# A change to a kernel

A Trainium2 kernel in raw Bass. Each change is traced through the code before it is run; then its result is given, and at the end why.

## The inputs

From the reference program:

~~~python
D_MODEL = 1024
BATCH = 1
SEQ = 512
DEPTH = 1
PLE_DIM = 256
HEAD_DIM = 64
D_CONF = 3 * D_MODEL // 8
D_SHORT = 3 * D_MODEL // 8
D_POOL = D_MODEL - D_CONF - D_SHORT
D_IN = 2 * D_CONF + 3 * D_SHORT + D_POOL
IN_SPLITS = tuple(int(v) for v in np.cumsum([D_CONF, D_CONF, D_SHORT, D_SHORT, D_SHORT]))
CONF_KERNEL = 31
SHORT_KERNEL = 3
POOL_WINDOWS = (2, 4, 8, 16)
N_POOL_GROUPS = len(POOL_WINDOWS)
POOL_GROUP = D_POOL // N_POOL_GROUPS
N_EXPERTS = 32
TOP_K = 4
D_EXPERT = D_MODEL
SWIGLU_LIMIT = 7.0
SWIGLU_ALPHA = 1.702
MOE_BLOCK = 128
LN_EPS = 1e-5
DEEPNORM_ALPHA = float((2 * DEPTH) ** 0.25)
DEEPNORM_BETA = float((8 * DEPTH) ** -0.25)
ATTN_WIDTH = D_MODEL // 2
ATTN_HEADS = 8
ATTN_HEAD_DIM = ATTN_WIDTH // ATTN_HEADS
DILATED_PAIRS = ((128, 1), (512, 4), (2048, 16))
ATTN_BLOCK = 128
ROPE_THETA = 10000.0
HGRN_WIDTH = D_MODEL - ATTN_WIDTH
HGRN_EXPAND = 128
HGRN_HEADS = HGRN_WIDTH // HGRN_EXPAND
HGRN_CHUNK = 16
NORM_EPS = 1e-6
def setup_inputs(seed=0):
    out = dict(first_inputs(seed))
    for name, value in second_inputs(seed + 1).items():
        if name != "x":
            out[name + "_2"] = value
    return out
def setup_inputs(seed=0):
    import zlib
    import numpy as np
    out = dict(_drawn_inputs(seed))
    spreads = {}
    factors = {'conv_a_b': 2.698,
     'ln_a_b': 3.908,
     'router_b': 2.71,
     'b_gate_up': 7.932,
     'b_down': 5.238,
     'norm1_w_2': 4.296,
     'hgrn_norm_w_2': 6.846,
     'norm2_w_2': 13.47,
     'final_norm_w_2': 7.444}
    for name, (base, spread) in spreads.items():
        noise = np.random.default_rng([zlib.crc32(name.encode()), seed]).standard_normal(out[name].shape)
        drawn = base * np.exp(spread * noise) if base else spread * noise
        out[name] = __import__('jax').numpy.asarray(drawn.astype(out[name].dtype))
    for name, factor in factors.items():
        out[name] = (out[name] * factor).astype(out[name].dtype)
    return out
~~~

## The kernel

This version passes the check below. Parts that the changes do not touch are left out, as marked.

~~~python
from contextlib import ExitStack
import numpy as np
import concourse.bass as bass
from concourse import mybir
ALU = mybir.AluOpType
ACT = mybir.ActivationFunctionType
AX = mybir.AxisListType
F32 = mybir.dt.float32
F32R = mybir.dt.float32r
I32 = mybir.dt.int32
U32 = mybir.dt.uint32
P = 128
S = 512
# ... lines 14 to 22 left out
E = 32
TOPK = 4
# ... lines 25 to 30 left out
CAP = 96
BLOCKS = (S * TOPK + E * (CAP - 1)) // CAP
TABLE = BLOCKS + 4
LEAST_BLOCKS = -(-S * TOPK // CAP)
MAX_PER_EXPERT = -(-S // CAP)
META = 64
NB_META = 57
META_T = META - 1
META_LAST = META - 2
CHUNKS = 2
ROUNDS = 3
GU_PIECES = 8
PIECES = 12
ORDER = [0, 1, 10, 11, 2, 3, 4, 5, 6, 7, 8, 9]
PLACE = [ORDER.index(i) for i in range(PIECES)]
# ... lines 46 to 66 left out
CH = 4096
# ... lines 68 to 83 left out
for _name, _n in (("conv_a_w", NC_T * CONV_A), ("conv_a_b", NC_T), ("ln_a_g", NC_T), ("ln_a_b", NC_T),
                  ("conv_b_w", NC_T * CONV_B), ("pool_scale", 2), ("ln1_g", KT), ("ln1_b", KT),
                  ("norm1", KT), ("norm2", KT), ("hg_norm", HG_HEADS), ("lb", 2 * HG_HEADS),
                  ("eps", 2), ("expert", 1)):
# ... lines 88 to 99 left out
    def wait(self, but=0):
        self.eng.wait_ge(self.sem, self.base + self.n - but)
def build(nc, a):
    ctx = ExitStack()
    with ctx:
# ... lines 105 to 109 left out
        with ExitStack() as alias:
            ring_r = [alias.enter_context(nc.sbuf_tensor(f"ring_r{n}", [P, w], F32R)) for n, w in enumerate(parts)]
# ... lines 112 to 124 left out
        meta = sb("meta", [1, META], I32)
        small = sb("small", [P, 128])
        bank = [ctx.enter_context(nc.psum_tensor(f"bank{i}", [P, 512], F32)) for i in range(8)]
# ... lines 128 to 131 left out
        def ring_at(at, n, of=None):
# ... lines 133 to 140 left out
        ones = cst[:, P:2 * P]
        before = cst[:, 2 * P:3 * P]
        xT = v(0, KT * S).rearrange("p (k t) -> p k t", k=KT)
        x_hi = ring_at(5 * CH, KT * S, ring_r).rearrange("p (k t) -> p k t", k=KT)
        x_lo = ring_at(4 * CH, KT * S, ring_r).rearrange("p (k t) -> p k t", k=KT)
# ... lines 146 to 158 left out
        AV, AG, CG, BV, BG, PL = [0, 2, 4], [1, 3, 5], [6, 8, 10], [7, 9, 11], [14, 15, 16], [12, 13]
# ... lines 160 to 186 left out
        bias_wide = v(12288, 4 * 512)
        bias_row = v(4096, 4 * 512)[CAP:CAP + 1, :]
# ... lines 189 to 198 left out
        raw_w = [ring_at(n * HW, HW) for n in range(PIECES)]
        w_lo = [ring_at(n * HW, HW, ring_r) for n in range(PIECES)]
# ... lines 201 to 252 left out
        on = c2[:, 2 * S:6 * S].rearrange("p (j c) -> p j c", j=TT)
# ... lines 254 to 277 left out
        names = """xT_in consts_in xtok_in start_in ln_rows_in late_in table_zeroed h_out scattered y_out z_ready z_evac
            pads_ready conv_ready sq_ready mean_ready var_ready std_ready ln_a_ready sgl_ready pool_in_ready
            pool_ready short_ready zhi_done zlo_done lgT_ready pool_out_ready mixT_ready mix_ready mix_evac v1_ready s1_ready hn_ready hT_done_a
            hT_done_v hnT_ready h_ready router_ready mask_ready pos_ready e_ready meta_ready dest_ready
            gm_ready gT_ready GT_ready bdn_parts pleg_ready plep_ready ple_parts ple_evac bdn_ready bdn_done idx_in sum_begun
            idx_kept tok_kept rows_in bias_in bias_spread seeded hi_done lo_done used gate_done
            sig_done act_ready xt_ready x_hi x_lo turned act_hi act_lo y_copied row_sel_ready sums_ready c2_in s2_ready x2_ready ss_ready
# ... lines 285 to 292 left out
        raw_in = [sem(f"raw_in{n}") for n in range(PIECES)]
# ... lines 294 to 305 left out
        def after(b, s):
            return b * PIECES + (s + 1)
# ... lines 308 to 323 left out
        def out_rows(eng, n):
            q = 2 - n
            eng.wait_ge(chunk_in[q], 16 * (PRE_SLOT.count(q) + len(range(q, HALVES, RING2)) + 1))
            return slot(q).rearrange("p (k c) -> p k c", k=KT)
        def bdn_bank(g):
            return bank[3] if g == 6 else bank[5 * (g % 2)]
        def xt_bank(b, q):
            return bank[6 + q] if isinstance(b, int) and b == 0 else bank[4 + q]
        def ffn_used(f):
            return 2 * f + 2 if f < FFN_T else 2 * FFN_T + (f - FFN_T) + 1
        block = ctx.enter_context(nc.Block())
        @block.sync
        def _(sp):
            x_rows = a["xT"].rearrange("p (k t) -> p k t", k=KT)
            sp.dma_start(xT[:, 0:2, :], x_rows[:, 0:2, :]).then_inc(s["start_in"], 16)
            sp.dma_start(slot(0)[:, 0:CH // 4], a["wd"][0, :, 0:CH // 4]).then_inc(s["start_in"], 16)
            sp.dma_start(xT[:, 2:KT, :], x_rows[:, 2:KT, :]).then_inc(s["xT_in"], 16)
            sp.dma_start(slot(0)[:, CH // 4:CH // 2], a["wd"][0, :, CH // 4:CH // 2]).then_inc(s["xT_in"], 16)
            sp.dma_start(slot(0)[:, CH // 2:CH], a["wd"][0, :, CH // 2:CH]).then_inc(chunk_in[0], 16)
            for n in range(1, PRE):
                if n == 2:
                    sp.wait_ge(s["consts_in"], 16 * 9)
                if n in pre_used:
                    sp.wait_ge(s[pre_used[n][0]], pre_used[n][1])
                sp.dma_start(slot(PRE_SLOT[n])[:, 0:chunk_cols(n)], a["wd"][n, :, 0:chunk_cols(n)])\
                  .then_inc(chunk_in[PRE_SLOT[n]], 16)
            sp.wait_ge(s["meta_ready"], 3)
            T = sp.value_load(meta[0:1, META_T:META_T + 1], min_val=LEAST_BLOCKS, max_val=BLOCKS)
# ... lines 352 to 360 stand in the diff
                    elif i == 6:
                        sp.wait_ge(s["plep_ready"], 2 * TT)
                    elif i == 7:
                        sp.wait_ge(s["bdn_ready"], 2 * TT)
                    elif i == 8:
# ... lines 366 to 371 stand in the diff
            sp.dma_start(rowvec[:, D:2 * D], a["rows"][3:4, :].broadcast_to([P, D])).then_inc(s["ln_rows_in"], 16)
            def more_loads(b):
                with sp.If(b[0] < T):
                    block_loads(b[0], False)
                    if b[1:]:
                        more_loads(b[1:])
            with sp.Fori(1, BLOCKS, ROUNDS) as b:
                more_loads([b + q for q in range(ROUNDS)])
            for n in range(HALVES):
                if n < RING2:
                    sp.wait_ge(s["used"], last * PIECES + (PLACE[2 * n + 1] + 1))
                else:
                    sp.wait_ge(s[post_used[n - RING2][0]], post_used[n - RING2][1])
                sp.dma_start(p_raw[n % RING2], a["wp"][n]).then_inc(chunk_in[n % RING2], 16)
                if n == 1:
                    sp.wait_ge(s["y_out"], last * 16)
                    for i in range(TT):
                        sp.dma_start(acc[:, i, :], sum_dram[i * P:(i + 1) * P, :]).then_inc(sum_in[i], 16)
                if n == 2:
                    sp.wait_ge(s["used"], last * PIECES + (PLACE[7] + 1))
                    sp.dma_start(token_row[0:CAP, :], a["tokens"].broadcast_to([CAP, S])).then_inc(s["late_in"], 16)
                    sp.dma_start(c2[:, S:4 * S], a["c2"]).then_inc(s["c2_in"], 16)
                    sp.dma_start(lmask, a["lmask"].rearrange("p (l s) -> p l s", l=8)).then_inc(s["c2_in"], 16)
            for n in range(2):
                sp.wait_ge(s["vt_ready"], 4 + 4 * n)
                sp.dma_start(slot(2 - n), a["wo"][n]).then_inc(chunk_in[2 - n], 16)
            for f in range(FFN_HALVES):
                if f == 0:
                    sp.wait_ge(s["vt_ready"], 8)
                elif f == 2:
                    sp.wait_ge(s["sc_done"], HEADS * TT)
                    sp.wait_ge(s["oT_ready"], TT)
                elif f >= FRAW:
# ... lines 405 to 418 left out
        def _(pool):
# ... lines 420 to 425 left out
            pool.dma_start(slot_dram.rearrange("(p n) o -> p (n o)", p=CAP).bitcast(I32), a["table0"]).then_inc(s["table_zeroed"], 16)
            pool.wait_ge(s["ln_rows_in"], 32)
            for i in range(TT):
                pool.wait_ge(s["hn_ready"], TT)
                pool.tensor_tensor(acc[:, i, :], hn[:, i, :], rowvec[:, 0:D], ALU.mult).then_inc(s["h_ready"], 1)
                pool.wait_ge(s["h_ready"], 2 * i + 1)
                pool.tensor_tensor(acc[:, i, :], acc[:, i, :], rowvec[:, D:2 * D], ALU.add).then_inc(s["h_ready"], 1)
                pool.wait_ge(s["h_ready"], 2 * i + 2)
                pool.dma_start(h_dram[i * P:(i + 1) * P, :], acc[:, i, :]).then_inc(s["h_out"], 16)
            pool.wait_ge(s["table_zeroed"], 16)
            pool.wait_ge(s["dest_ready"], 1)
            for i in range(TT):
                for k in range(TOPK):
                    c = i * TOPK + k
                    pool.indirect_dma_start(slot_dram, bass.IndirectOffsetOnAxis(ap=dest[:, c:c + 1], axis=0),
                                            pairs[:, 4 * c:4 * c + 4], None).then_inc(s["scattered"], 16)
            pool.wait_ge(s["scattered"], 16 * TT * TOPK)
            pool.dma_start(places_row, slot_dram.rearrange("(p n) o -> p (n o)", p=CAP)).then_inc(s["idx_in"], 16)
            pool.wait_ge(s["idx_in"], 16)
            pool.wait_ge(s["h_out"], 16 * TT)
            pool.wait_ge(s["meta_ready"], 3)
            T = pool.value_load(meta[0:1, META_T:META_T + 1], min_val=LEAST_BLOCKS, max_val=BLOCKS)
            def wait_counted(name, value):
                pool.wait_ge(s[name], value)
                pool.sem_inc(s["pool_waited"], 1)
            def gather(b):
                pool.tensor_copy(idx_tok[0:CAP, :], places[0:CAP, bass.ds(b, 1), 1]).then_inc(s["tok_kept"], 1)
                wait_counted("tok_kept", b + 1)
# ... lines 454 to 460 stand in the diff
                pool.partition_broadcast(bias_wide, bias_row).then_inc(s["bias_spread"], 1)
            def keep_rows(b):
                pool.tensor_copy(idx_row[0:CAP, :], places[0:CAP, bass.ds(b, 1), 0]).then_inc(s["idx_kept"], 1)
                pool.tensor_copy(gate_cur[0:CAP, :], places[0:CAP, bass.ds(b, 1), 2].bitcast(F32)).then_inc(s["idx_kept"], 1)
            def rows_out(b):
                wait_counted("y_copied", b * 2 + 2)
                wait_counted("idx_kept", b * 2 + 2)
                pool.indirect_dma_start(sum_dram, bass.IndirectOffsetOnAxis(ap=idx_row[0:CAP, :], axis=0),
                                        y_sb[0:CAP, :], None, bounds_check=S + CAP - 1, compute_op=ALU.add)\
# ... lines 470 to 479 stand in the diff
                keep_rows(b)
            gather(0)
            for i in range(TT):
                if i == TT - 1:
                    pool.wait_ge(s["pleg_ready"], 2 * TT)
                    step(pool.memset(spare_cols.bitcast(F32), 0.0))
                if i == 0:
                    wait_counted("rows_in", 16)
                    spread_bias(0, True)
                pool.wait_ge(s["bdn_done"], 2 * i + 2)
                pool.dma_start(sum_dram[i * P:(i + 1) * P, :], acc[:, i, :]).then_inc(s["sum_begun"], 16)
            block_pool(0, True)
            pool.wait_ge(s["sum_begun"], 16 * TT)
            def more_pool(b):
                with pool.If(b[0] < T):
                    block_pool(b[0], False)
                    if b[1:]:
                        more_pool(b[1:])
            with pool.Fori(1, BLOCKS, ROUNDS) as b:
                more_pool([b + q for q in range(ROUNDS)])
            def head_queries(h):
                lo = (h % 2) * DH
                other = DH - lo
                if h < 2:
                    pool.wait_ge(s["rot_done"], 1 if h == 0 else 8)
                    step(pool.memset(q_only[h][other:other + DH, :], 0.0))
                else:
                    pool.wait_ge(s["sc_ready"], TT * (h - 1))
# ... lines 508 to 511 left out
        def _(act):
# ... lines 513 to 522 left out
            def z_hi(c):
                chunk(act, c)
                act.activation(zw_hi[c], zw_raw[c], ACT.Copy).then_inc(s["zhi_done"], 1)
            act.wait_ge(s["xT_in"], 32)
            act.activation(x_hi[:, 0:KT // 2, :], xT[:, 0:KT // 2, :], ACT.Copy).then_inc(s["zhi_done"], 1)
            act.activation(x_hi[:, KT // 2:KT, :], xT[:, KT // 2:KT, :], ACT.Copy).then_inc(s["zhi_done"], 1)
            z_hi(1)
            for j in range(17):
# ... lines 531 to 534 left out
                act.activation(dst, bank[j % 4][:, :], ACT.Sigmoid if j in AG else ACT.Copy).then_inc(s["z_evac"], 1)
# ... lines 536 to 541 left out
            for rows in WO_ROWS:
                for n in range(2):
                    chunk(act, 5 + n)
                    act.activation(wo_hi[n][:, rows], wo_raw[n][:, rows], ACT.Copy).then_inc(s["zhi_done"], 1)
            def mix_hi(k):
                act.activation(mixT_hi[k], mixT[k], ACT.Copy).then_inc(s["zhi_done"], 1)
# ... lines 548 to 551 left out
            act.activation(rs_a, bank[5][:, :], ACT.Sqrt, bias=eps_ln, scale=1.0 / C_CONF).then_inc(s["std_ready"], 1)
            for i in range(2):
                act.wait_ge(s["pool_out_ready"], i + 1)
                act.activation(z[:, PL[i], :], bank[6 + i][:, :], ACT.Copy, scale=pcol("pool_scale", i))\
# ... lines 556 to 565 left out
            for i in range(TT):
                act.wait_ge(s["v1_ready"], i + 1)
                act.activation(rstd[:, i:i + 1], mva[:, i, 1:2], ACT.Sqrt, bias=eps_ln).then_inc(s["s1_ready"], 1)
# ... lines 569 to 571 left out
            for k in range(0, KT, 2):
                act.wait_ge(s["hnT_ready"], k + 1)
                act.activation(hT[:, k, :], bank[k][:, :], ACT.Identity, bias=pcol("ln1_b", k), scale=pcol("ln1_g", k))\
                   .then_inc(s["hT_done_a"], 1)
            act.wait_ge(s["router_ready"], 1)
            act.activation(lgT[0:E, :], bank[0][0:E, :], ACT.Copy).then_inc(s["lgT_ready"], 1)
            act.wait_ge(s["e_ready"], 1)
            act.activation(gate[:, :, :], gate[:, :, :], ACT.Exp).then_inc(s["e_ready"], 1)
            def split_hi(b, s_, first=False, end=None):
                landed(act, b, s_)
                if end is not None:
                    act.wait_ge(s["used"], after(end, PIECES + s_ - 4))
                elif not first or s_ >= 8:
                    act.wait_ge(s["used"], after(b, s_ - 4))
                elif s_ == 1:
                    act.wait_ge(s["plep_ready"], 2 * TT)
                    act.wait_ge(s["ple_evac"], 6)
                elif s_ == 4:
                    act.wait_ge(s["bdn_ready"], 2 * TT)
                elif s_ == 5:
                    act.wait_ge(s["ple_evac"], 2 * TT)
                elif s_ == 6:
                    act.wait_ge(s["used"], after(0, 1))
                elif s_ == 7:
                    act.wait_ge(s["used"], after(0, 4))
                act.activation(w_hi[pair(first, s_)], raw_w[ORDER[s_]], ACT.Copy)\
                   .then_inc(s["hi_done"], counted(first or end is not None, s_))
            def ple_gate(g):
                act.wait_ge(s["pleg_ready"], g + 1)
                if g >= 4:
                    act.wait_ge(s["ple_evac"], g - 3)
                act.activation(sgate[g % 4], bank[1 + g % 2][:, :], ACT.Sigmoid)
                act.wait_ge(s["plep_ready"], g + 1)
                act.activation(pproj[g % 4], bank[3 + g % 2][:, :], ACT.Copy).then_inc(s["ple_parts"], 1)
            act.wait_ge(s["h_ready"], 2 * TT)
            act.wait_ge(s["hnT_ready"], KT)
            def gathered_hi(b):
                act.wait_ge(s["xt_ready"], b + 1)
                for q in range(2):
# ... lines 611 to 620 stand in the diff
                if g == 2:
                    act.wait_ge(s["gT_ready"], 1)
                    act.activation(GT, bank[6][:, :], ACT.Copy).then_inc(s["GT_ready"], 1)
# ... lines 624 to 632 stand in the diff
                   .then_inc(s["sig_done"], 1)
            def turned_hi(b, c):
                act.wait_ge(s["turned"], b * CHUNKS + (c + 1))
# ... lines 636 to 657 stand in the diff
                for n in range(2):
                    act.activation(y_sb[0:CAP, n * 512:(n + 1) * 512], bank[6 + n][0:CAP, :], ACT.Copy,
                                   scale=gate_cur[0:CAP, :]).then_inc(s["y_copied"], 1)
            def first_chunk(b, first=False):
                sigmoids(b, 0)
                split_hi(b, 9, first)
# ... lines 664 to 670 stand in the diff
            for s_ in range(6, 9):
                split_hi(0, s_, True)
            first_chunk(0, True)
            def half_hi(h):
                half_in(act, h)
                act.activation(p_hi[h % RING2], p_raw[h % RING2], ACT.Copy).then_inc(s["fhi_done"], 1)
            def block_act(b):
# ... lines 678 to 685 stand in the diff
                seeds(b, 1)
                for s_ in range(4, 8):
                    split_hi(b, s_)
                outputs(b - 1)
                split_hi(b, 8)
                first_chunk(b)
            def rest_act(b):
                sigmoids(last, 1)
                split_hi(b, 2, end=last)
                turned_hi(last, 1)
                split_hi(b, 3, end=last)
                half_hi(0)
                half_hi(1)
                outputs(last)
            def more_act(b):
                with act.If(b[0] < T):
                    block_act(b[0])
                    if b[1:]:
                        more_act(b[1:])
            with act.Fori(1, BLOCKS + 1, ROUNDS) as b:
                with act.If(b <= T):
                    more_act([b + q for q in range(ROUNDS)])
                    with act.If(T < b + ROUNDS):
                        rest_act(T)
            def deviation(i):
                act.wait_ge(s["v1_ready"], TT + i + 1)
                act.activation(rstd[:, i:i + 1], mva[:, i, 1:2], ACT.Sqrt, bias=eps_ln).then_inc(s["s2_ready"], 1)
            def mean_square(i):
# ... lines 714 to 716 left out
                act.activation(rstd[:, 4 + i:5 + i], rstd[:, 4 + i:5 + i], ACT.Sqrt, bias=eps_rms, scale=1.0 / D)\
                   .then_inc(s["ss_ready"], 1)
            def normed(i):
                act.wait_ge(s["x2_ready"], X2_ROOT[i])
                act.activation(un[:, i, :], h2[:, i, :], ACT.Copy, scale=rstd[:, 4 + i:5 + i]).then_inc(s["un_ready"], 1)
# ... lines 722 to 731 left out
            for k in range(KT):
                act.wait_ge(s["unT_ready"], k + 1)
                act.activation(uT_hi[:, k, :], bank[k][:, :], ACT.Copy, scale=pcol("norm1", k)).then_inc(s["uT_done_a"], 1)
# ... lines 735 to 737 left out
            for j in range(20):
# ... lines 739 to 741 left out
                elif j < 8:
                    act.activation(hF[:, (j - 4) * S:(j - 3) * S], bank[j % 2][:, :], ACT.Sigmoid).then_inc(s["hsig_ready"], 1)
                elif j < 12:
                    act.activation(hG[:, j - 8, :], bank[j % 2][:, :], ACT.Sigmoid).then_inc(s["hsig_ready"], 1)
                else:
# ... lines 747 to 749 left out
                    act.activation(raw[:, m % 2, :], bank[j % 2][:, :], ACT.Copy).then_inc(s["p_evac"], 1)
# ... lines 751 to 756 left out
            def vt_out(g):
# ... lines 758 to 760 left out
                act.activation(v_tok[:, g, :] if g < 4 else i_tok[:, g - 4, :], bank[6 + g % 2][:, :], ACT.Copy)\
                   .then_inc(s["vt_evac"], 1)
            def probs_out(u):
# ... lines 764 to 767 left out
                act.activation(pTa[i], bank[2 + u % 2][:, 0:(i + 1) * P], ACT.Copy).then_inc(s["pt_evac"], 1)
            def head_out(h):
                act.wait_ge(s["pv_ready"], TT * (h + 1))
                lo = (h % 2) * DH
                act.activation(mix_att[lo:lo + DH, h // 2, :], bank[4 + h % 2][lo:lo + DH, :], ACT.Copy)\
                   .then_inc(s["pv_evac"], 1)
            def hgrn_evac(j):
# ... lines 775 to 777 left out
                act.activation(on[:, j, :], bank[6 + j % 2][:, :], ACT.Copy)
# ... lines 779 to 782 left out
            def exps(u):
# ... lines 784 to 787 left out
                act.activation(ex[i], sc[i], ACT.Exp, bias=att_s[:, i:i + 1], scale=-1.0,
                               accum_out=att_s[:, AHEAD + i:AHEAD + i + 1]).then_inc(s["e2_ready"], 1)
            def wo_part_hi(q, n):
                out_rows(act, n)
                act.activation(wo2_hi[n][q], wo2_raw[n][:, wo_rows[q]], ACT.Copy).then_inc(s["fhi_done"], 1)
            def head_pair_hi(k):
                act.wait_ge(s["pv_evac"], 2 * k + 2)
                act.activation(mixed_hi[k], mixed[k], ACT.Copy).then_inc(s["fhi_done"], 1)
# ... lines 796 to 801 left out
            for u in range(HEADS * TT):
# ... lines 803 to 818 left out
                elif u in WO_AT[2:4]:
                    head_pair_hi(WO_AT.index(u) - 2)
            act.wait_ge(s["o_evac"], TT)
            act.activation(hms, hms, ACT.Sqrt, bias=eps_rms, scale=1.0 / P).then_inc(s["ostd_ready"], 1)
# ... lines 823 to 827 left out
            for j in range(TT):
                act.wait_ge(s["hmix_ready"], j + 1)
                act.activation(hg_hi[:, :, j * P:(j + 1) * P], mix_hg[:, :, j * P:(j + 1) * P], ACT.Copy).then_inc(s["fhi_done"], 1)
            def ffn_hi(f):
# ... lines 832 to 834 left out
                elif f >= 1:
                    act.wait_ge(s["o2_ready"], 2 * TT)
                act.activation(f_hi[f % FPAIRS], fraw_w[f % FRAW], ACT.Copy).then_inc(s["fhi_done"], 1)
            def tile_hi(k):
# ... lines 839 to 841 left out
                act.activation(kt_hi[:, k % 4, :], fact[:, k, :], ACT.Copy).then_inc(s["kt_hi"], 1)
            ffn_hi(0)
            for i in range(TT):
# ... lines 845 to 847 left out
                act.activation(rstd[:, i:i + 1], rstd[:, i:i + 1], ACT.Sqrt, bias=eps_rms, scale=1.0 / D)\
                   .then_inc(s["ss_ready"], 1)
            for k in range(KT):
                act.wait_ge(s["unT_ready"], KT + k + 1)
                act.activation(u2T_hi[:, k, :], bank[k][:, :], ACT.Copy, scale=pcol("norm2", k)).then_inc(s["u2T_hi"], 1)
# ... lines 853 to 870 left out
            for i in range(TT - 1):
# ... lines 872 to 874 left out
                mean_root(i, 2 * i + 1, bias=eps_rms)
# ... lines 876 to 881 left out
            mean_root(i, 2 * i + 2, bias=rstd[:, 1:2])
        @block.tensor
        def _(pe):
# ... lines 885 to 889 left out
            def product(out, x_hi, x_lo, w_hi, w_lo, start, stop):
                pe.matmul(out, x_hi, w_hi, start=start, stop=False, skip_group_check=True)
                pe.matmul(out, x_hi, w_lo, start=False, stop=False, skip_group_check=True)
                return pe.matmul(out, x_lo, w_hi, start=False, stop=stop, skip_group_check=True)
# ... lines 894 to 908 left out
            def z_tile(j):
# ... lines 910 to 914 left out
                for k in range(KT):
                    ins = product(bank[j % 4][:, :], hi[:, k, at:at + P], lo[:, k, at:at + P], x_hi[:, k, :], x_lo[:, k, :],
# ... lines 917 to 929 left out
            accumulate(bank[4][:, :], [(ones, z[:, t, :]) for t in AV]).then_inc(s["asum_ready"], 1)
# ... lines 931 to 936 left out
            accumulate(bank[5][:, :], [(ones, z[:, t, :]) for t in AG]).then_inc(s["var_ready"], 1)
# ... lines 938 to 1004 left out
            for i in range(TT):
                accumulate(bank[5][:, i * E:(i + 1) * E],
                           [(ones, mask[:, j, :]) for j in range(i)] + [(before, mask[:, i, :])])
            accumulate(bank[5][:, TT * E:(TT + 1) * E], [(ones, mask[:, j, :]) for j in range(TT)])\
                .then_inc(s["pos_ready"], 1)
            ple(1)
            pe.wait_ge(s["gm_ready"], 2)
            for i in range(TT):
                ins = pe.transpose(bank[6][:, i * P:(i + 1) * P], gates[:, i, :, :].rearrange("p r e -> p (r e)"), ident)
            ins.then_inc(s["gT_ready"], 1)
            def gathered(b):
                pe.wait_ge(s["rows_in"], b * 16 + 16)
                for k in range(KT):
                    ins = pe.transpose(xt_bank(b, k // 4)[:, (k % 4) * CAP:(k % 4 + 1) * CAP],
                                       xg[0:CAP, k * P:(k + 1) * P], ident[0:CAP, 0:CAP])
                ins.then_inc(s["xt_ready"], 1)
            def bias_down(g):
                i, n = divmod(g, 2)
                if g >= 2:
                    pe.wait_ge(s["bdn_done"], g - 1)
                else:
                    pe.wait_ge(s["meta_ready"], 1)
                if g == 6:
                    pe.wait_ge(s["ple_parts"], 2 * TT - 1)
                pe.matmul(bdn_bank(g)[:, :], GT[:, i * P:(i + 1) * P], bdn_parts[:, n * 512:(n + 1) * 512],
                          start=True, stop=True).then_inc(s["bdn_ready"], 1)
            ple(2)
            ple(3)
            pe.wait_ge(s["GT_ready"], 3)
            pe.wait_ge(s["bdn_parts"], 2)
            for g in range(4, 2 * TT):
# ... lines 1036 to 1050 stand in the diff
                for r in range(4):
                    ins = pe.transpose(bank[4 + c][:, r * CAP:(r + 1) * CAP],
                                       act_sb[c][0:CAP, r * P:(r + 1) * P], ident[0:CAP, 0:CAP])
                ins.then_inc(s["turned"], 1)
            def gate_up(b, s_, first=False):
                i = ORDER[s_]
                c, at = divmod(i, 4)
                pe.wait_ge(s["lo_done"], after(b, s_))
                hi, lo = (w.rearrange("p (k h n) -> p k h n", k=2, h=2) for w in (w_hi[pair(first, s_)], w_lo[i]))
                for q in range(2):
                    k = 2 * at + q
                    for h in range(2):
                        ins = product(bank[2 * c + h][:, :], xT_hi[:, k, :], xT_lo[:, k, :],
                                      hi[:, q, h, :], lo[:, q, h, :], False, k == KT - 1)
                        if k == KT - 1 and h == 0:
                            ins.then_inc(s["gate_done"], 1)
                ins.then_inc(s["used"], counted(first, s_))
            def down(b, s_, edge=False):
                i = ORDER[s_]
                d = i - GU_PIECES
                pe.wait_ge(s["lo_done"], after(b, s_))
                hi, lo = (w.rearrange("p (r c) -> p r c", r=2) for w in (w_hi[s_ % PAIRS], w_lo[i]))
                for r in range(2):
                    k = 2 * d + r
                    for n in range(2):
                        ins = product(bank[6 + n][:, :], actT_hi[:, k, :], actT_lo[:, k, :],
                                      hi[:, r, n * 512:(n + 1) * 512], lo[:, r, n * 512:(n + 1) * 512],
                                      k == 0, k == KT - 1)
                ins.then_inc(s["used"], counted(edge, s_))
            def rest_of_down(b, last=False):
                pe.wait_ge(s["act_lo"], b * CHUNKS)
                down(b, 2, last)
                down(b, 3)
            def block_pe(b, first):
                pe.wait_ge(s["x_lo"], b + 1)
                if first:
                    pe.wait_ge(s["pool_steps"], 4)
                pe.wait_ge(s["seeded"], b * CHUNKS + 1)
# ... lines 1089 to 1096 left out
                if first:
                    pe.wait_ge(s["ple_parts"], 2 * TT)
                    pe.wait_ge(s["bdn_done"], 2 * TT)
                pe.wait_ge(s["seeded"], b * CHUNKS + 2)
# ... lines 1101 to 1105 left out
                pe.wait_ge(s["act_lo"], b * CHUNKS + 1)
# ... lines 1107 to 1131 left out
            def more_pe(b):
                with pe.If(b[0] < T):
# ... lines 1134 to 1136 left out
            with pe.Fori(1, BLOCKS + 1, ROUNDS) as b:
                with pe.If(b <= T):
                    more_pe([b + q for q in range(ROUNDS)])
                    with pe.If(T < b + ROUNDS):
                        sum_begun(0)
                        turn(last, 1)
                        rest_of_down(T, True)
                        token_sums(T)
# ... lines 1145 to 1151 left out
            def p_tile(j):
# ... lines 1153 to 1156 left out
                elif 6 <= j < 10:
                    pe.wait_ge(s["hsig_ready"], j - 1)
                elif 10 <= j < 14:
                    pe.wait_ge(s["p_evac_v"], j - 5)
                elif j >= 14:
# ... lines 1162 to 1169 left out
            def level(n):
# ... lines 1171 to 1175 left out
                for h in range(HG_HEADS):
# ... lines 1177 to 1182 left out
                    elif n == TILE_LEVELS + 1:
# ... lines 1184 to 1254 left out
            def w_out(g, first, last):
                i, n = divmod(g, 2)
                w = out_rows(pe, n)
                for k in range(first, last):
# ... lines 1259 to 1266 left out
                if last == KT:
# ... lines 1268 to 1291 left out
            for g in range(2, 5):
                if g == 2:
                    pe.wait_ge(s["pt_evac"], HEADS * TT)
                elif g == 4:
# ... lines 1296 to 1357 left out
        def _(dve):
# ... lines 1359 to 1362 left out
            for q in range(2):
                half = slice(q * KT // 2, (q + 1) * KT // 2)
                dve.wait_ge(s["zhi_done"], q + 1)
                dve.tensor_tensor(x_lo[:, half, :], xT[:, half, :], x_hi[:, half, :].bitcast(F32), ALU.subtract)\
# ... lines 1367 to 1503 left out
            step(dve.tensor_tensor_scan(end, ones[:, 0:E], nblk, 0.0, ALU.mult, ALU.add))
# ... lines 1505 to 1523 left out
            dve.tensor_copy(meta[0:1, 0:NB_META], metaf[0:1, 0:NB_META]).then_inc(s["meta_ready"], 1)
            step(dve.tensor_scalar(metaf[0:1, META_LAST:META_LAST + 1], end[0:1, E - 1:E], -1.0, None, ALU.add))
            dve.tensor_copy(meta[0:1, META_LAST:META_LAST + 1], metaf[0:1, META_LAST:META_LAST + 1])\
               .then_inc(s["meta_ready"], 1)
            dve.tensor_copy(meta[0:1, META_T:META], end[0:1, E - 1:E]).then_inc(s["meta_ready"], 1)
# ... lines 1529 to 1533 left out
                rows = slice(r * E, (r + 1) * E)
                dve.tensor_tensor(GT[rows, :], bank[6][rows, :], GT[rows, :].bitcast(F32), ALU.subtract).then_inc(s["GT_ready"], 1)
            def split_lo(b, s_, edge=False, first=False):
                i = ORDER[s_]
                dve.wait_ge(s["hi_done"], after(b, s_))
                dve.tensor_tensor(w_lo[i], raw_w[i], w_hi[pair(first, s_)].bitcast(F32), ALU.subtract)\
                   .then_inc(s["lo_done"], counted(edge, s_))
            dve.wait_ge(s["h_out"], 16 * TT)
            def gathered_lo(b):
                dve.wait_ge(s["x_hi"], b + 1)
                for q in range(2):
                    ins = dve.tensor_tensor(xT_lo[:, 4 * q:4 * q + 4, 0:CAP],
                                            xt_bank(b, q)[:, 0:4 * CAP].rearrange("p (k s) -> p k s", k=4),
                                            xT_hi[:, 4 * q:4 * q + 4, 0:CAP].bitcast(F32), ALU.subtract)
                ins.then_inc(s["x_lo"], 1)
            def gated(g):
                i, n = divmod(g, 2)
                part = acc[:, i, n * 512:(n + 1) * 512]
                dve.wait_ge(s["ple_parts"], g + 1)
                dve.tensor_tensor(plet, sgate[g % 4], pproj[g % 4], ALU.mult).then_inc(s["ple_evac"], 1)
                dve.wait_ge(s["ple_evac"], g + 1)
                dve.wait_ge(s["h_ready"], 2 * i + 2)
                step(dve.scalar_tensor_tensor(part, part, ALPHA, plet, ALU.mult, ALU.add))
            def biased(g):
                part = acc[:, g // 2, g % 2 * 512:(g % 2 + 1) * 512]
                dve.wait_ge(s["bdn_ready"], g + 1)
                dve.tensor_tensor(part, part, bdn_bank(g)[:, :], ALU.add).then_inc(s["bdn_done"], 1)
            for g in range(4):
# ... lines 1562 to 1576 stand in the diff
                                  bank[4 + c][:, 0:4 * CAP].rearrange("p (k s) -> p k s", k=4),
                                  actT_hi[:, 4 * c:4 * c + 4, 0:CAP].bitcast(F32), ALU.subtract)\
                   .then_inc(s["act_lo"], 1)
            def activations(b, c):
                own = Steps(dve, s["moe_dve"], b * (2 * CHUNKS) + 2 * c)
                up, sig = up_sb[0:CAP, :], sig_sb[0:CAP, :]
                dve.wait_ge(s["used"], after(b, 5 + 4 * c))
                own.mark(dve.tensor_scalar(up, bank[2 * c + 1][0:CAP, :], 1.0 - LIMIT, 1.0 + LIMIT, ALU.max, ALU.min))
                dve.wait_ge(s["sig_done"], b * CHUNKS + (c + 1))
                own(dve.tensor_tensor(sig, bank[2 * c][0:CAP, :], sig, ALU.mult))
                dve.scalar_tensor_tensor(act_sb[c][0:CAP, :], sig, TOP_GATE, up, ALU.min, ALU.mult)\
                   .then_inc(s["act_ready"], 1)
            def first_chunk(b, first=False):
                activations(b, 0)
                split_lo(b, 9, first, first)
                split_lo(b, 10, first, first)
                turned_lo(b, 0)
                split_lo(b, 11, first, first)
            split_lo(0, 1, True, True)
            for s_ in range(4, 9):
                split_lo(0, s_, True, True)
            first_chunk(0, True)
            def block_dve(b):
                split_lo(b, 0)
                gathered_lo(b)
                activations(b - 1, 1)
                split_lo(b, 1)
                split_lo(b, 2)
# ... lines 1605 to 1608 left out
            def rest_dve(b):
                activations(last, 1)
                split_lo(b, 2, True)
                turned_lo(last, 1)
                split_lo(b, 3)
            def more_dve(b):
                with dve.If(b[0] < T):
# ... lines 1616 to 1618 left out
            with dve.Fori(1, BLOCKS + 1, ROUNDS) as b:
                with dve.If(b <= T):
                    more_dve([b + q for q in range(ROUNDS)])
                    with dve.If(T < b + ROUNDS):
                        rest_dve(T)
# ... lines 1624 to 1656 left out
            dve.wait_ge(s["idx_kept"], T * 2)
# ... lines 1658 to 1665 left out
            second_norm(1)
            combine(2)
            first_root(1).then_inc(s["x2_ready"], 1)
            combine(3)
            second_norm(2)
            second_norm(3)
            first_rms(2)
            first_rms(3)
            for k in range(KT):
                dve.wait_ge(s["uT_done_a"], k + 1)
                dve.scalar_tensor_tensor(uT_lo[k], bank[k][:, :], pcol("norm1", k), uT_hi[:, k, :].bitcast(F32),
                                         ALU.mult, ALU.subtract).then_inc(s["uT_done_v"], 1)
            half_lo(2)
            H4 = HG_HEADS
            l0, l1 = par[:, PAR["lb"]:PAR["lb"] + H4], par[:, PAR["lb"] + H4:PAR["lb"] + 2 * H4]
            e0, e1, top, lb, lb1 = (small[:, n * H4:(n + 1) * H4] for n in range(5))
            step(dve.tensor_tensor(top, l0, l1, ALU.max))
            step(dve.tensor_tensor(e0, l0, top, ALU.subtract))
            dve.tensor_tensor(e1, l1, top, ALU.subtract).then_inc(s["lb_ready"], 1)
            dve.wait_ge(s["lb_ready"], 2)
            step(dve.tensor_tensor(top, e0, e1, ALU.add))
            step(dve.reciprocal(top, top))
            step(dve.tensor_tensor(lb, e0, top, ALU.mult))
            step(dve.tensor_tensor(lb1, e1, top, ALU.mult))
            for j in range(4):
                part = hQ[:, j * S:(j + 1) * S]
                dve.wait_ge(s["hsig_ready"], j + 1)
                dve.tensor_tensor(part, part, bank[j % 2][:, :], ALU.mult).then_inc(s["p_evac_v"], 1)
# ... lines 1694 to 1699 stand in the diff
                step(dve.tensor_scalar(part, part, lb1[:, j:j + 1], lb[:, j:j + 1], ALU.mult, ALU.add))
                ins = dve.tensor_scalar(hK[:, j * S:(j + 1) * S], part, -1.0, 1.0, ALU.mult, ALU.add)
                if j == 3:
                    ins.then_inc(s["fK_ready"], 1)
                if j % 2 == 0:
                    half_lo(4 + j // 2)
            def rotate(m):
                dve.wait_ge(s["p_evac"], m + 1)
                if m == 0:
                    dve.wait_ge(s["c2_in"], 32)
                step.mark(dve.tensor_tensor(qkT[:, m, :], raw[:, m % 2, :], cosT, ALU.mult))
                dve.wait_ge(swap_in[m % 2], 64 * (m // 2 + 1))
                step(dve.tensor_tensor(swp[:, m % 2, :], swp[:, m % 2, :], sinT, ALU.mult))
                dve.tensor_tensor(qkT[:, m, :], qkT[:, m, :], swp[:, m % 2, :], ALU.add).then_inc(s["rot_done"], 1)
            for n in range(LEVELS + 1):
                dve.wait_ge(s["lv_ready"], n + 1)
                if n == 0:
                    dve.wait_ge(s["fK_ready"], 1)
                    dve.tensor_tensor(hQ, hQ, hF, ALU.mult).then_inc(s["lv_upd"], 1)
                    dve.wait_ge(s["c2_in"], 32)
                elif n < LEVELS:
                    L = 1 << (n - 1)
                    qv = hQ.rearrange("p (n a l) -> p n a l", a=2, l=L)
                    kv = hK.rearrange("p (n a l) -> p n a l", a=2, l=L)
                    tv = tot[n - 1].rearrange("p (n a) -> p n a", a=2)
                    N = HG_HEADS * S // (2 * L)
                    dve.wait_ge(s["lv_upd"], n)
                    step.mark(dve.tensor_tensor(tot[n], tv[:, :, 0], tv[:, :, 1], ALU.mult))
# ... lines 1728 to 1732 left out
                for h in range(HG_HEADS):
# ... lines 1734 to 1738 left out
                    elif n == TILE_LEVELS + 1:
# ... lines 1740 to 1781 left out
            for u in range(HEADS * TT):
# ... lines 1783 to 1790 left out
                elif u - 1 in WO_AT[2:4]:
# ... lines 1792 to 1874 left out
def constants():
# ... lines 1876 to 1878 left out
    c["cst"] = np.concatenate([np.eye(P), np.ones((P, P)), p[:, None] < p[None, :]], axis=1).astype(f)
    t = np.arange(S)
    windows = np.repeat([[2, 4], [8, 16]], P // 2, axis=1).reshape(2, P)
    c["invcnt"] = (1.0 / np.minimum(t[None, None, :] + 1, windows.T[:, :, None])).astype(f).reshape(P, 2 * S)
# ... lines 1883 to 1889 left out
    c["expert"] = np.where(p < 2 * E, p % E, -1).astype(f)[:, None]
# ... lines 1891 to 1906 left out
def kernel(**inputs):
# ... lines 1908 to 1931 left out
    gu = x["w_gate_up"][0].reshape(E, 4, 2, P, 2, CHUNKS, 512)
# ... lines 1933 to 1945 left out
    arrays["par"] = np.concatenate(
        [per_channel(x["conv_a_w"][0]), per_channel(x["conv_a_b"]), per_channel(x["ln_a_g"]), per_channel(x["ln_a_b"]),
# ... lines 1948 to 1950 left out
         np.tile(np.array([[LN_EPS, NORM_EPS]], np.float32), (P, 1)), c.pop("expert")], axis=1)
# ... lines 1952 to 1962 left out
    bgu = np.zeros((P, 4 * 512), np.float32)
    bgu[0:E] = bgu[E:2 * E] = x["b_gate_up"][0].reshape(E, 2, CHUNKS, 512).transpose(0, 2, 1, 3).reshape(E, -1)
    arrays["bgu"] = bgu
# ... lines 1966 to 1976 left out
~~~

## The check

Each version is built for the chip and then run in the instruction-level simulator with its race detector on. The run must end, and the outputs must be finite and agree with the reference within bounds. A version can fail by a data race, a semaphore race, a deadlock, NaN or inf, wrong values, a read of memory that it has not written, or a refusal by the build. The simulator fills memory that was never written with NaN and refuses most reads of bytes that still belong to an earlier tile.

## Change 1, to the kernel above

~~~diff
--- before.py
+++ after.py
@@ -352,9 +352,8 @@
             last = sp.value_load(meta[0:1, META_LAST:META_LAST + 1], min_val=LEAST_BLOCKS - 1, max_val=BLOCKS - 1)
             def block_loads(b, first):
                 expert = sp.value_load(meta[0:1, bass.ts(b, 1)], min_val=0, max_val=E - 1)
-                if not first:
-                    sp.wait_ge(s["bias_spread"], b)
-                sp.dma_start(bias_row, a["bgu"][bass.ts(expert, 1), :]).then_inc(s["bias_in"], 16)
+                if first:
+                    sp.dma_start(bias_row, a["bgu"][bass.ts(expert, 1), :]).then_inc(s["bias_in"], 16)
                 for i in range(PIECES):
                     if not first:
                         sp.wait_ge(s["used"], after(b, PLACE[i]) if i >= 10 else after(b - 1, PLACE[i]))
@@ -366,6 +365,10 @@
                         sp.wait_ge(s["pleg_ready"], 2 * TT)
                     sp.dma_start(raw_w[i], a["wmoe"][bass.ts(expert, 1), i].rearrange("o p n -> (o p) n"))\
                       .then_inc(raw_in[i], 16)
+                    if i == (PIECES - 1 if first else 3):
+                        following = sp.value_load(meta[0:1, bass.ds(b + 1, 1)], min_val=0, max_val=E - 1)
+                        sp.wait_ge(s["bias_spread"], b + 1)
+                        sp.dma_start(bias_row, a["bgu"][bass.ts(following, 1), :]).then_inc(s["bias_in"], 16)
             block_loads(0, True)
             sp.wait_ge(s["h_ready"], 2 * TT)
             sp.dma_start(rowvec[:, 0:D], a["rows"][2:3, :].broadcast_to([P, D])).then_inc(s["ln_rows_in"], 16)
@@ -454,7 +457,7 @@
                 pool.indirect_dma_start(xg[0:CAP, :], None, h_dram,
                                         bass.IndirectOffsetOnAxis(ap=idx_tok[0:CAP, :], axis=0))\
                     .then_inc(s["rows_in"], 16)
-            def spread_bias(b, first):
+            def spread_bias(b, first=False):
                 wait_counted("bias_in", b * 16 + 16)
                 if not first:
                     wait_counted("seeded", b * CHUNKS)
@@ -470,10 +473,10 @@
                     .then_inc(s["y_out"], 16)
             def block_pool(b, first):
                 wait_counted("rows_in", b * 16 + 16)
-                if not first:
-                    spread_bias(b, first)
                 wait_counted("xt_ready", b + 1)
                 gather(b + 1)
+                wait_counted("rows_in", b * 16 + 32)
+                spread_bias(b + 1)
                 if not first:
                     rows_out(b - 1)
                     wait_counted("y_out", b * 16)
@@ -611,10 +614,30 @@
                     ins = act.activation(xT_hi[:, 4 * q:4 * q + 4, 0:CAP],
                                          xt_bank(b, q)[:, 0:4 * CAP].rearrange("p (k s) -> p k s", k=4), ACT.Copy)
                 ins.then_inc(s["x_hi"], 1)
+            def seeds(b, c, first=False):
+                if c == 0:
+                    act.wait_ge(s["bias_spread"], b + 1)
+                    if first:
+                        act.wait_ge(s["bdn_done"], 5)
+                    else:
+                        act.wait_ge(s["act_ready"], b * CHUNKS - 1)
+                elif first:
+                    act.wait_ge(s["bdn_done"], 7)
+                else:
+                    act.wait_ge(s["act_ready"], b * CHUNKS)
+                for h in range(2):
+                    q = 2 * c + h
+                    ins = act.activation(bank[q][:, :], bias_wide[:, q * 512:(q + 1) * 512], ACT.Identity if h else ACT.Copy,
+                                         **(dict(bias=ones[:, 0:1]) if h else {}))
+                ins.then_inc(s["seeded"], 1)
             for g in range(2 * TT):
                 if g == 2 * TT - 1:
+                    act.wait_ge(s["meta_ready"], 3)
+                    T = act.value_load(meta[0:1, META_T:META_T + 1], min_val=LEAST_BLOCKS, max_val=BLOCKS)
+                    last = act.value_load(meta[0:1, META_LAST:META_LAST + 1], min_val=LEAST_BLOCKS - 1, max_val=BLOCKS - 1)
                     act.wait_ge(s["pleg_ready"], 2 * TT)
                     gathered_hi(0)
+                    seeds(0, 0, True)
                 ple_gate(g)
                 if g == 2 * TT - 2:
                     split_hi(0, 0, True)
@@ -624,9 +647,6 @@
                 if g == 0:
                     act.wait_ge(s["late_in"], 32)
                     act.activation(bdn_parts, bdn, ACT.Copy).then_inc(s["bdn_parts"], 1)
-            act.wait_ge(s["meta_ready"], 3)
-            T = act.value_load(meta[0:1, META_T:META_T + 1], min_val=LEAST_BLOCKS, max_val=BLOCKS)
-            last = act.value_load(meta[0:1, META_LAST:META_LAST + 1], min_val=LEAST_BLOCKS - 1, max_val=BLOCKS - 1)
             def sigmoids(b, c):
                 act.wait_ge(s["gate_done"], b * CHUNKS + (c + 1))
                 act.activation(sig_sb[0:CAP, :], bank[2 * c][0:CAP, :], ACT.Sigmoid, scale=SW_ALPHA)\
@@ -636,22 +656,6 @@
                 act.activation(actT_hi[:, 4 * c:4 * c + 4, 0:CAP],
                                bank[4 + c][:, 0:4 * CAP].rearrange("p (k s) -> p k s", k=4), ACT.Copy)\
                    .then_inc(s["act_hi"], 1)
-            def seeds(b, c, first=False):
-                if c == 0:
-                    act.wait_ge(s["bias_spread"], b + 1)
-                    if first:
-                        act.wait_ge(s["bdn_done"], 5)
-                    else:
-                        act.wait_ge(s["x_lo"], b + 1)
-                elif first:
-                    act.wait_ge(s["bdn_done"], 7)
-                else:
-                    act.wait_ge(s["act_ready"], b * CHUNKS)
-                for h in range(2):
-                    q = 2 * c + h
-                    ins = act.activation(bank[q][:, :], bias_wide[:, q * 512:(q + 1) * 512], ACT.Identity if h else ACT.Copy,
-                                         **(dict(bias=ones[:, 0:1]) if h else {}))
-                ins.then_inc(s["seeded"], 1)
             def outputs(b):
                 act.wait_ge(s["used"], after(b + 1, 3))
                 act.wait_ge(s["idx_kept"], b * 2 + 2)
@@ -664,7 +668,6 @@
                 split_hi(b, 10, first)
                 turned_hi(b, 0)
                 split_hi(b, 11, first)
-            seeds(0, 0, True)
             for s_ in (1, 4, 5):
                 split_hi(0, s_, True)
             seeds(0, 1, True)
@@ -678,8 +681,8 @@
                 split_hi(b, 0)
                 sigmoids(b - 1, 1)
                 gathered_hi(b)
+                seeds(b, 0)
                 split_hi(b, 1)
-                seeds(b, 0)
                 split_hi(b, 2)
                 turned_hi(b - 1, 1)
                 split_hi(b, 3)
@@ -1036,15 +1039,15 @@
                 if g < 2 * TT - 1:
                     ple(g)
                 else:
+                    pe.wait_ge(s["meta_ready"], 3)
+                    T = pe.value_load(meta[0:1, META_T:META_T + 1], min_val=LEAST_BLOCKS, max_val=BLOCKS)
+                    last = pe.value_load(meta[0:1, META_LAST:META_LAST + 1], min_val=LEAST_BLOCKS - 1, max_val=BLOCKS - 1)
                     ple_gate(g)
                     ple_proj(g)
                 if g == 2 * TT - 2:
                     gathered(0)
                 bias_down(2 * g - 8)
                 bias_down(2 * g - 7)
-            pe.wait_ge(s["meta_ready"], 3)
-            T = pe.value_load(meta[0:1, META_T:META_T + 1], min_val=LEAST_BLOCKS, max_val=BLOCKS)
-            last = pe.value_load(meta[0:1, META_LAST:META_LAST + 1], min_val=LEAST_BLOCKS - 1, max_val=BLOCKS - 1)
             pe.wait_ge(s["ple_parts"], 2 * TT - 1)
             def turn(b, c):
                 pe.wait_ge(s["act_ready"], b * CHUNKS + (c + 1))
@@ -1562,15 +1565,15 @@
                 gated(g)
             for g in range(4, 2 * TT):
                 if g == 2 * TT - 1:
+                    dve.wait_ge(s["meta_ready"], 3)
+                    T = dve.value_load(meta[0:1, META_T:META_T + 1], min_val=LEAST_BLOCKS, max_val=BLOCKS)
+                    last = dve.value_load(meta[0:1, META_LAST:META_LAST + 1], min_val=LEAST_BLOCKS - 1, max_val=BLOCKS - 1)
                     gathered_lo(0)
                 gated(g)
                 if g == 2 * TT - 2:
                     split_lo(0, 0, True, True)
                 biased(2 * g - 8)
                 biased(2 * g - 7)
-            dve.wait_ge(s["meta_ready"], 3)
-            T = dve.value_load(meta[0:1, META_T:META_T + 1], min_val=LEAST_BLOCKS, max_val=BLOCKS)
-            last = dve.value_load(meta[0:1, META_LAST:META_LAST + 1], min_val=LEAST_BLOCKS - 1, max_val=BLOCKS - 1)
             def turned_lo(b, c):
                 dve.wait_ge(s["act_hi"], b * CHUNKS + (c + 1))
                 dve.tensor_tensor(actT_lo[:, 4 * c:4 * c + 4, 0:CAP],
@@ -1694,6 +1697,7 @@
                 if j == 2:
                     half_lo(3)
             step.mark(dve.memset(AT, 0.0))
+            dve.wait_ge(s["bias_spread"], T + 1)
             for j in range(4):
                 part = hF[:, j * S:(j + 1) * S]
                 dve.wait_ge(s["hsig_ready"], 5 + j)
~~~

### Trace

1. The hunks in order.
- H1 (SP, `block_loads`): the top-of-block load of `bias_row` stays only for `first`; the wait on `bias_spread >= b` goes.
- H2 (SP): after piece 11 (first block) or piece 3 (others), reads `meta[b + 1]`, waits `bias_spread >= b + 1`, loads `bias_row`, `bias_in` +16.
- H3 (Pool): `spread_bias` gets a default `first=False`.
- H4 (Pool, `block_pool`): `spread_bias(b)` is replaced by a wait `rows_in >= 16b + 32` and `spread_bias(b + 1)` after `gather(b + 1)`; touches `bias_wide`, `bias_in`, `seeded`, `bias_spread`.
- H5 (ACT): `seeds` defined earlier; for c = 0, not first, the wait `x_lo >= b + 1` becomes `act_ready >= 2b - 1`; `T`, `last` loads and `seeds(0, 0, True)` (banks 0, 1) move before `ple_gate(7)`.
- H6, H7, H8 (ACT): old loads, old `seeds`, old `seeds(0, 0, True)` call removed.
- H9 (ACT, `block_act`): `seeds(b, 0)` moves before `split_hi(b, 1)`.
- H10 (PE), H11 (DVE): `meta_ready` wait and `T`, `last` loads move into trip g = 7.
- H12 (DVE): new wait `bias_spread >= T + 1` before the `hF` loop.

2. Counts of the bias chain. SP issues one load for block 0, then one per block b = 0..T-1: T + 1 loads, `bias_in` ends at 16(T + 1). Pool runs `spread_bias(0, True)`, then `spread_bias(b + 1)` for b = 0..T-1. Trip b = 0: waits `bias_in >= 32`, `seeded >= 2`. Trip b = 5: `bias_in >= 112`, `seeded >= 12`. Trip b = T-1: `bias_in >= 16T + 16`, `seeded >= 2T`. ACT seeds blocks 0..T-1 twice each, so `seeded` reaches 2T. `bias_spread` ends at T + 1, the value H12 waits for. All counts are reachable.

3. Overwrites in that chain. The load for block b + 1 waits `bias_spread >= b + 1`, so the broadcast that read `bias_row` has completed, and only one load is in flight on `bias_in`. `spread_bias(b + 1)` rewrites `bias_wide` after `seeded >= 2(b + 1)`, which is the second increment of block b. The new `rows_in >= 16b + 32` is met by `gather(b + 1)`, the only gather in flight.

4. Is there a cycle? SP blocks after piece 3 of block b on spread b, issued in `block_pool(b - 1)`. That needs `xt_ready >= b` and both seeds of block b - 1, none of which needs pieces 4..11 of block b. The lines of PE that place `gathered` (1107 to 1131) are left out. For block 0, SP waits `bias_spread >= 1` after piece 11; Pool issues spread 0 at i = 0 with no wait on later pieces. `rows_out(b - 1)` now stands behind `seeds(b, 1)`; in `block_act(b)`, `seeds(b, 1)` precedes `outputs(b - 1)`, which `rows_out` awaited already through `y_copied`. No cycle there.

5. `meta[b + 1]`. BLOCKS = (2048 + 32·95) // 96 = 5088 // 96 = 53, so the index reaches at most 53, below `NB_META` = 57, and `dve.tensor_copy(meta[0:1, 0:NB_META], ...)` writes it before `meta_ready` 3. The value at index T is formed in left-out lines 1505 to 1523.

6. The moved `meta_ready >= 3` waits. DVE posts all three increments (lines 1524 to 1528) before its `gated` loop, so ACT, PE and DVE meet them at g = 7 as they did after the loop.

7. The new wait for `seeds(b, 0)`. Banks 0 and 1 were last read by `activations(b - 1, 0)`, whose increment is number 2(b - 1) + 1 = 2b - 1: b = 1 gives 1, b = 5 gives 9. It follows the read of bank 1 and the read of bank 0 through `own`. `xt_bank(b, q)` for b ≥ 1 is banks 4, 5, so the dropped `x_lo` wait guarded banks 0, 1 only through DVE order. The new wait closes it directly.

8. `seeds(0, 0, True)` before `ple_gate(7)`: can its waits be met? `bdn_done >= 5` needs `biased(4)`, in DVE trip g = 6, after `gated(6)` (`ple_parts >= 7`, posted by ACT's `ple_gate(6)`, earlier in program order) and `split_lo(0, 0)` (needs `split_hi(0, 0)`, ACT trip g = 6). PE's `bias_down(4)` is in its trip g = 6, after `gathered(0)`. `bias_spread >= 1` needs `rows_in >= 16` and `bias_in >= 16` only. No deadlock.

9. Which banks does the seed write? For c = 0, q = 2c + h gives `bank[0]` and `bank[1]`. Bank 0 is `bdn_bank(g)` for g = 0, 2, 4 (`bank[5 * (g % 2)]`, g = 6 goes to bank 3); `bdn_done >= 5` covers the last read, `biased(4)`.

10. Bank 1. ACT's `ple_gate(g)` reads `act.activation(sgate[g % 4], bank[1 + g % 2][:, :], ACT.Sigmoid)`. g = 6 reads bank 1, g = 7 reads bank 2. In ACT order, `ple_gate(6)` comes before the seed and `ple_gate(7)` does not touch bank 1. The gate values of trip 7 therefore survive. The projection banks `3 + g % 2` are 3 and 4, also untouched.

11. Is the read of bank 1 in `ple_gate(6)` ordered before the seed's write? The Sigmoid carries no increment, but the Copy behind it posts `ple_parts` 7; `gated(6)` waits for it, `biased(4)` follows on DVE and posts `bdn_done` 5, which the seed waits for. The old position had the same chain and no further link to that read. PE's last write to bank 1, gate 6, is covered by `act.wait_ge(s["pleg_ready"], 2 * TT)` just above.

12. Does PE start block 0 too early now that `seeded` reaches 1 sooner? `block_pe(0, True)` follows `bias_down(7)` and `pe.wait_ge(s["ple_parts"], 2 * TT - 1)`, then waits `x_lo >= 1`, `seeded >= 1`. Chunk 0 writes banks 0 and 1, which `ple_gate(7)` does not read. Before chunk 1 (banks 2, 3) stand `ple_parts >= 8` and `bdn_done >= 8`. The early `down` pieces write banks 6, 7 in left-out lines 1089 to 1096; `x_lo >= 1` covers the readers there.

13. Accumulation onto the seed: `gate_up` uses `start=False`. The Trainium skill, "PSUM — Partial Sum Buffer", states that ScalarE writes leave the written-bits alone and a matmul adds only where the bit is set. The last PE writes before the seed are unchanged: `bias_down(4)` on bank 0 (`start=True`, all 512 columns) and gate 6 on bank 1. No PE write to these banks lies between the new and the old seed position.

14. The extra load and broadcast for block T. `bias_row` lies at 4096..6143, `bias_wide` at 12288..14335 of the `v` arena; the extra spread follows `seeded >= 2T`, during block T-1. Pool then runs `rows_out(T - 2)` behind it, and SP waits `y_out >= last * 16` before reloading `acc`. H12 orders DVE's later work. Which later tensors alias these ranges is in left-out lines.

15. Weighing. No count fails and no cycle appears. The riskiest new access is the seed of bank 1 between `ple_gate(6)` and `ple_gate(7)`, closed by `act.wait_ge(s["bdn_done"], 5)` and the parity of `bank[1 + g % 2]`. The remaining risks are reuse of the bias ranges after spread T and the value at `meta[T]`. The version is forecast to pass.

Verdict before the run: it passes the check (chance of passing: 70 in 100).

### Result

The version failed with a data race.

~~~text
RaceCondition: Serialization hazard (Pool instruction with Q7 core 0 reading SBUF partitions 96-111 then Pool instruction with Q7 core 6 reading SBUF partitions 96-111): the earlier instruction is Pool instruction #56 and engine Pool is only synchronized with Pool instructions through #54 when the current instruction issues; two Q7 cores both reading, or both writing, the same 16 SBUF partitions at the same time can corrupt data and hang the Pool engine (seen on trn2 hardware). Make the Pool engine wait for the earlier instruction's completion before it issues the current one.
Earlier instruction:
I-916 :  PL PartitionBroadcast out=[dt.float32@room_set+12288:[[24576, 128], [1, 2048]]] in=[dt.float32@room_set+2363392:[[24576, 1], [1, 2048]]] isa_opcode=240 verify=True op_name=PartitionBroadcast _channels=128  update:S[bias_spread]++1
Current instruction:
I-929 :  PL DMACopy out=[dt.float32@sum_rows_set:[[1024, 608], [1, 1024]]] in=[dt.float32@room_set+8192:[[24576, 96], [1, 1024]], dt.uint32@idx_row_set:[[1, 96], [1, 1]], R[Pool_val_607_927]] queue=qPoolDynamic mode=Copy oob_is_err=True cce_op=AluOpType.add single_packet=False ant_dge_precooked=False  update:S[y_out]+=16
~~~

## Trying a fix

The earlier instruction, #56, is the `partition_broadcast` of `spread_bias`: its input starts at partition 96, so Q7 core 0 reads 96-111. The current one is the accumulating `indirect_dma_start` of `rows_out`, charged with core 6 on the same partitions. Before the change, `gather(b + 1)` stood between them; its `tok_kept` wait covered a copy issued behind the broadcast. H4 puts `spread_bias(b + 1)` behind the gather. The `y_copied` and `idx_kept` waits in `rows_out(b - 1)` count other, earlier work, so Pool is known only through #54. Pool must wait for `bias_spread` to reach the broadcast's own count, b + 1 for `spread_bias(b)`, before going on. Inside `spread_bias` this also covers block 0's broadcast ahead of the `sum_dram` DMA.

~~~diff
--- before.py
+++ after.py
@@ -463,4 +463,5 @@
                     wait_counted("seeded", b * CHUNKS)
                 pool.partition_broadcast(bias_wide, bias_row).then_inc(s["bias_spread"], 1)
+                wait_counted("bias_spread", b + 1)
             def keep_rows(b):
                 pool.tensor_copy(idx_row[0:CAP, :], places[0:CAP, bass.ds(b, 1), 0]).then_inc(s["idx_kept"], 1)
~~~

Each broadcast is now complete before Pool issues another instruction. The count is exact: spread 0 makes 1, `spread_bias(b + 1)` makes b + 2. The wait needs only the instruction just issued, so it adds no cycle, and the next increment follows it in Pool order. `pool_waited` rises once more per spread; a left-out reader could depend on that. Reuse of the bias ranges after spread T, or the value at `meta[T]`, may hide another fault. Passing is more likely. Chance of passing: 77 in 100.

The patched version passed the check.

The run confirms that the added wait removes the reported hazard and that the counts, `pool_waited` included, are met; the patched version was not run on a chip. It cures the fault and keeps every hunk. Pool gives up the overlap of its broadcast with `keep_rows(0)` in block 0, and with the first `sum_dram` DMA after spread 0. The need for the wait at that second place is unproven: the kernel passed without it. H12 was not tested alone.

## Why change 1 failed

The rule comes from the message: two Q7 cores must not both read, or both write, the same 16 partitions at once. The Trainium skill, "GPSIMD Engine Reference", states that consecutive Pool instructions are no barrier between cores.

Before the change two things protected the scatter. The `tok_kept` wait stood between, and the preceding broadcast was spread b, whose completion `outputs(b - 1)` carries through `seeds(b, 0)` and its wait for `bias_spread` ≥ b + 1. After the change that chain is one short of the b + 2 that the moved broadcast posts. The message reports corruption and hangs on trn2; a chip was not run.

The trace in hindsight. No step examined the moved broadcast against its Pool neighbours. Step 4 noted "`rows_out(b - 1)` now stands behind `seeds(b, 1)`" and tested only for a cycle. Step 14 wrote "Pool then runs `rows_out(T - 2)` behind it" and gave `bias_row` as "4096..6143" without its partition; it took Pool program order as sufficient, unchecked. On the bias ranges, step 3 covered only overwrites of `bias_row` and `bias_wide`.

The printed code showed the missing order, though not the scatter's read on core 6: `bias_row` is `[CAP:CAP + 1, :]`, a cross-partition source, and in the changed Pool code no wait between the broadcast of `spread_bias(b + 1)` and the scatter of `rows_out(b - 1)` implies that broadcast's completion.

The counts of steps 2, 5 and 7 hold. Step 12's remark that early `down` pieces stand in left-out lines was a guess; the printed splits of block 0 skip positions 2 and 3, which hold those pieces, so it likely does not apply to block 0. Step 15 was wrong to call the seed of bank 1 the riskiest new access, and it left the broadcast's order against the scatter out of its risks. Its two residual risks, `meta[T]` and reuse of the bias ranges, remain in the patched version, which passed the simulator.

To carry over. When a Pool instruction is moved whose operand does not start at partition 0, such as this `partition_broadcast`, find the next Pool instructions, indirect DMAs included. Where a different Q7 core would read, or would write, the same 16 partitions, check that a wait that implies the moved instruction's completion, or an explicit drain, stands between. Such a wait may count its own increment or, as `tok_kept` did here, that of a Pool compute instruction issued behind it. If the cover comes through another engine's semaphore, recount it with the shifted block index.
